# A change to a kernel

A Trainium2 kernel in Tile. Each change is traced through the code before it is run; then its result is given, and at the end why.

## The inputs

From the reference program:

~~~python
D_MODEL = 1024
BATCH = 1
SEQ = 1024
DEPTH = 2
CTX_LEN = 256
GRID_W = 64
N_MIXERS = 3
ROPE_BASE = 10000.0
EPS = 1e-6
BLOCK = 128
A_HEADS = 16
A_KV_HEADS = 4
A_GROUP = A_HEADS // A_KV_HEADS
A_HEAD_DIM = D_MODEL // A_HEADS
A_WIDTH = A_HEADS * A_HEAD_DIM
A_KV_WIDTH = A_KV_HEADS * A_HEAD_DIM
A_IN = 2 * A_WIDTH + 2 * A_KV_WIDTH
WINDOW = 128
B_HEADS = 16
B_NOPE = 64
B_ROPE = 32
B_V = 64
B_Q_LORA = D_MODEL // 2
B_KV_LORA = D_MODEL // 4
B_WIDTH = B_HEADS * B_V
B_IN = B_Q_LORA + B_KV_LORA + B_ROPE + B_WIDTH
C_INNER = 2 * D_MODEL
C_HEAD_DIM = 64
C_HEADS = C_INNER // C_HEAD_DIM
C_GROUPS = 4
C_HPG = C_HEADS // C_GROUPS
C_STATE = 128
C_CONV_K = 3
C_CHUNK = 128
C_CONV_DIM = C_INNER + 2 * C_GROUPS * C_STATE
C_IN = C_INNER + C_CONV_DIM + 2 * C_HEADS
DT_MIN = 1e-3
DT_MAX = 1e-1
kernel_name = "hybrid_interleaved_swa_mla_ssd_prefix_ctx"
F32 = jnp.float32
_drawn_inputs = setup_inputs
def setup_inputs(seed: int = 0) -> dict:
    key = jax.random.key(seed)
    ks = iter(jax.random.split(key, 40))
    def nrm(shape, scale):
        return jax.random.normal(next(ks), shape, jnp.float32) * scale
    def gain(shape):
        return 1.0 + nrm(shape, 0.05)
    D = D_MODEL
    n_a, n_b, n_c = (len(range(k, DEPTH, N_MIXERS)) for k in range(N_MIXERS))
    dt_cols = jnp.where(jnp.arange(C_IN) >= C_INNER + C_CONV_DIM, 0.1, 1.0).astype(jnp.float32)
    dt0 = jnp.exp(jax.random.uniform(next(ks), (n_c, 2, C_HEADS), jnp.float32, math.log(DT_MIN), math.log(DT_MAX)))
    a_init = jax.random.uniform(next(ks), (n_c, 2, C_HEADS), jnp.float32, 1.0, 16.0)
    return {
        "x": nrm((BATCH, SEQ, D), 1.0),
        "c": nrm((BATCH, D), 1.0),
        "ctx": nrm((BATCH, CTX_LEN, D), 1.0),
        "c_ctx": nrm((D,), 1.0),
        "ada_w": nrm((DEPTH, D, 3 * D), 0.5 * D ** -0.5),
        "ada_b": nrm((DEPTH, 3 * D), 0.02),
        "norm_g": gain((DEPTH, D)),
        "final_g": gain((D,)),
        "a_w_in": nrm((n_a, D, A_IN), D ** -0.5),
        "a_sink": nrm((n_a, A_HEADS), 1.0),
        "a_w_out": nrm((n_a, A_WIDTH, D), A_WIDTH ** -0.5),
        "b_w_in": nrm((n_b, D, B_IN), D ** -0.5),
        "b_q_norm": gain((n_b, B_Q_LORA)),
        "b_w_uq": nrm((n_b, B_Q_LORA, B_HEADS * (B_NOPE + B_ROPE)), B_Q_LORA ** -0.5),
        "b_kv_norm": gain((n_b, B_KV_LORA)),
        "b_w_ukv": nrm((n_b, B_KV_LORA, B_HEADS * (B_NOPE + B_V)), B_KV_LORA ** -0.5),
        "b_w_out": nrm((n_b, B_WIDTH, D), B_WIDTH ** -0.5),
        "c_w_in": nrm((n_c, D, C_IN), D ** -0.5) * dt_cols,
        "c_conv_w": nrm((n_c, C_CONV_K, C_CONV_DIM), C_CONV_K ** -0.5),
        "c_conv_b": nrm((n_c, C_CONV_DIM), 0.02),
        "c_dt_bias": dt0 + jnp.log(-jnp.expm1(-dt0)),
        "c_a_log": jnp.log(a_init),
        "c_d": 1.0 + nrm((n_c, C_HEADS), 0.1),
        "c_norm": gain((n_c, C_INNER)),
        "c_w_out": nrm((n_c, C_INNER, D), C_INNER ** -0.5),
    }
def setup_inputs(seed=0):
    import zlib
    import numpy as np
    out = dict(_drawn_inputs(seed))
    spreads = {}
    factors = {'ctx': 4.702,
     'ada_b': 8.0,
     'norm_g': 8.0,
     'a_sink': 8.0,
     'b_q_norm': 8.0,
     'b_w_uq': 4.357,
     'b_kv_norm': 8.0}
    for name, (base, spread) in spreads.items():
        noise = np.random.default_rng([zlib.crc32(name.encode()), seed]).standard_normal(out[name].shape)
        drawn = base * np.exp(spread * noise) if base else spread * noise
        out[name] = __import__('jax').numpy.asarray(drawn.astype(out[name].dtype))
    for name, factor in factors.items():
        out[name] = (out[name] * factor).astype(out[name].dtype)
    return out
~~~

## The kernel

This version passes the check below. Parts that the changes do not touch are left out, as marked.

~~~python
from contextlib import ExitStack
import numpy as np
import concourse.bass as bass
import concourse.tile as tile
from concourse import mybir
from concourse._compat import with_exitstack
F32 = mybir.dt.float32
F32R = mybir.dt.float32r
BF16 = mybir.dt.bfloat16
AF = mybir.ActivationFunctionType
ALU = mybir.AluOpType
AX = mybir.AxisListType
PSUM = bass.MemoryType.PSUM
DRAM = bass.MemoryType.DRAM
D = 1024
SEQ = 1024
CTX = 256
TOK = SEQ + CTX
NT = TOK // 128
NP = TOK // 256
EPS = 1e-6
KB = 256
R_KB = 152
F_KB = 67
NEG = -1e30
A_SCALE = 64 ** -0.5
B_SCALE = 96 ** -0.5
class Ring:
    def __init__(self, arena, offs_kb, words):
        self.bufs = [arena[:, int(o * KB) : int(o * KB) + words] for o in offs_kb]
        self.i = 0
    def next(self):
        b = self.bufs[self.i % len(self.bufs)]
        self.i += 1
        return b
def shp(ap, *dims):
    n = 1
    for d in dims:
        n *= d
    ap = ap[:, 0:n]
    if len(dims) == 1:
        return ap
    names = "abcdefg"[: len(dims)]
    kw = {c: d for c, d in zip(names[1:], dims[1:])}
    return ap.rearrange("p (" + " ".join(names) + ") -> p " + " ".join(names), **kw)
@with_exitstack
def kernel_body(ctx: ExitStack, tc: tile.TileContext, t, out, dbg=None):
    nc = tc.nc
    dbg = dbg or {}
    cpool = ctx.enter_context(tc.tile_pool(name="cpool", bufs=1))
    dpool = ctx.enter_context(tc.tile_pool(name="dpool", bufs=1, space=DRAM))
    ppool = ctx.enter_context(tc.tile_pool(name="ppool", bufs=1, space=PSUM))
    PB = ppool.tile([128, 8, 512], F32, name="PB")
    R = cpool.tile([128, R_KB * KB], F32R, name="arena_r")
    F = cpool.tile([128, F_KB * KB], F32, name="arena_f")
    ident = cpool.tile([128, 128], F32, name="ident")
    small = cpool.tile([128, 512], F32, name="small")
    krF = cpool.tile([128, NT, 32], F32, name="krF")
    q0_d = dpool.tile([4, 2, 2, 64, NT, 2, 128], F32, name="q0_d")
    g0_d = dpool.tile([8, 128, TOK], F32, name="g0_d")
    x1_d = dpool.tile([TOK, D], F32, name="x1_d")
    qn_d = dpool.tile([8, 128, 2, SEQ], F32, name="qn_d")
    qr_d = dpool.tile([4, 128, 2, SEQ], F32, name="qr_d")
    g1_d = dpool.tile([8, 128, SEQ], F32, name="g1_d")
    og_d = dpool.tile([8, 128, SEQ], F32, name="og_d")
    gate_d = dpool.tile([2, 2, D], F32, name="gate_d")
    load = nc.sync.dma_start
    load2 = nc.scalar.dma_start
    def r_at(kb, *dims):
        n = int(np.prod(dims))
        return shp(R[:, int(kb * KB) : int(kb * KB) + n], *dims)
    def f_at(kb, *dims):
        n = int(np.prod(dims))
        return shp(F[:, int(kb * KB) : int(kb * KB) + n], *dims)
    _so = [0]
    def sm(n):
        o = _so[0]
        _so[0] += n
        assert _so[0] <= 512
        return small[:, o : o + n]
    class Banks:
        def __init__(self, *banks):
            self.banks = banks
            self.i = 0
        def __call__(self):
            b = self.banks[self.i % len(self.banks)]
            self.i += 1
            if isinstance(b, int):
                return PB[:, b, :]
            return PB[:, b[0] : b[0] + 2, :].rearrange("p a b -> p (a b)")
    pss = Banks(0, 1, 2, 3, 4, 5)
    pst = Banks(6, 7)
    def split(hi, lo, src, lo_eng=None):
        nc.scalar.copy(hi, src)
        (lo_eng or nc.vector).tensor_sub(lo, src, hi.bitcast(F32))
    def mm3(o, a, b, first, last):
        (ah, al), (bh, bl) = a, b
        nc.tensor.matmul(o, ah, bh, start=first, stop=False)
        nc.tensor.matmul(o, al, bh, start=False, stop=False)
        nc.tensor.matmul(o, ah, bl, start=False, stop=last)
    cc = sm(16)
    load(out=cc, in_=t["cc"])
    sc = sm(16)
    nc.vector.memset(sc, 0.0)
    nc.scalar.activation(sc, sc, AF.Silu)
    nc.scalar.activation(sc, cc, AF.Silu)
    sc = shp(sc, 8, 2)
    mhalf = sm(1)
    nc.vector.memset(mhalf, -0.5)
    const = sm(2)
    nc.vector.memset(const[:, 0:1], 1.0)
    nc.vector.memset(const[:, 1:2], 0.0)
    adab = shp(sm(48), 2, 24)
    ng = shp(sm(16), 2, 8)
    nsink = sm(16)
    def load_small():
        load2(out=ident, in_=t["ident"])
        load2(out=adab, in_=t["adab_col"].rearrange("p (l j) -> p l j", l=2))
        load2(out=ng, in_=t["norm_g_col"].rearrange("p (l j) -> p l j", l=2))
        load2(out=nsink, in_=t["a_sink"].partition_broadcast(128))
        nc.vector.tensor_scalar_mul(nsink, nsink, -1.0)
    class AdaLN:
        def __init__(self, layer):
            self.layer = layer
            self.A = shp(sm(16), 8, 2)
            self.B = shp(sm(16), 8, 2)
        def set_cols(self, mt, what, h):
            l, j0 = self.layer, 8 * what + 4 * h
            bias = adab[:, l, j0 : j0 + 4].unsqueeze(2).to_broadcast([128, 4, 2])
            dst = (self.A if what else self.B)[:, 4 * h : 4 * h + 4]
            nc.vector.tensor_add(dst, mt, bias)
            if what:
                g = ng[:, l, 4 * h : 4 * h + 4].unsqueeze(2).to_broadcast([128, 4, 2])
                nc.vector.scalar_tensor_tensor(dst, dst, 1.0, g, ALU.add, ALU.mult)
    def norm_x(src, xr, junk):
        x = xr.next()
        load(out=x, in_=src)
        st = sm_ring()
        nc.scalar.activation(junk, x, AF.Square, accum_out=st[:, 0:1])
        nc.gpsimd.tensor_scalar(st[:, 1:2], st[:, 0:1], 1.0 / D, EPS, ALU.mult, ALU.add)
        nc.gpsimd.tensor_tensor(st[:, 2:3], st[:, 1:2], mhalf, ALU.pow)
        nc.vector.tensor_scalar_mul(x, x, st[:, 2:3])
        return x
    def turn_x(x, xt, j):
        for q in range(2):
            ps = shp(pst(), 4, 128)
            for c in range(4):
                nc.tensor.transpose(ps[:, c, :], x[:, (4 * q + c) * 128 : (4 * q + c + 1) * 128], ident)
            nc.scalar.copy(xt[:, 4 * q : 4 * q + 4, j * 128 : j * 128 + 128], ps)
    def build_x(p, src, xr, xtr, junk):
        xt = shp(xtr.next(), 8, 256)
        for j in range(2):
            turn_x(norm_x(src(2 * p + j), xr, junk), xt, j)
        return xt
    def build_h(p, xt, hT, A, B, fast=False, ks=range(8)):
        w = 1 if p == 0 else 0
        for k in ks:
            nc.vector.tensor_scalar(xt[:, k, :], xt[:, k, :], A[:, k, w : w + 1], B[:, k, w : w + 1], ALU.mult, ALU.add)
            if k % 2:
                hi = hT[:, 0, k - 1 : k + 1, :]
                nc.scalar.copy(hi, xt[:, k - 1 : k + 1, :])
                eng = nc.vector if fast or k % 4 == 1 else nc.gpsimd
                eng.tensor_sub(hT[:, 1, k - 1 : k + 1, :], xt[:, k - 1 : k + 1, :], hi.bitcast(F32))
    class SmallRing:
        def __init__(self, n, w):
            self.t = shp(sm(n * w), n, w)
            self.n = n
            self.i = 0
        def __call__(self):
            b = self.t[:, self.i % self.n, :]
            self.i += 1
            return b
    sm_ring = SmallRing(24, 4)
    sm_ring8 = SmallRing(6, 8)
    def load_w(dst, src, stage, nk, n, lo_eng=None, col0=0, k0=0):
        per = max(1, 512 // n)
        for k in range(k0, nk, per):
            st = shp(stage.next(), per, n)
            load(out=st, in_=src[k * 128 : (k + per) * 128, col0 : col0 + n].rearrange("(k p) n -> p k n", p=128))
            split(dst[:, 0, k : k + per, :], dst[:, 1, k : k + per, :], st, lo_eng or nc.gpsimd)
    def rope(o, u, cos, sin, nh, dim, tmp):
        hf = dim // 4
        nc.vector.tensor_mul(o, u, cos.unsqueeze(1).to_broadcast([128, nh, dim]))
        uv = u.rearrange("p h (a b c) -> p h a b c", a=2, b=2)
        sv = sin.rearrange("p (a b c) -> p a b c", a=2, b=2)
        tv = tmp.rearrange("p h (a b c) -> p h a b c", a=2, b=2)
        for b in range(2):
            nc.vector.tensor_mul(
                tv[:, :, :, b, :],
                uv[:, :, :, 1 - b, :],
                sv[:, :, b, :].unsqueeze(1).to_broadcast([128, nh, 2, hf]),
            )
        nc.gpsimd.tensor_add(o, o, tmp)
    hT = [r_at(16 * p, 2, 8, 256) for p in range(NP)]
    wst = [80, 96]
    kT = r_at(112, 4, TOK)
    V = r_at(132, NT, 4, 128)
    cosa = f_at(0, SEQ)
    sina = f_at(10, SEQ)
    stg = Ring(F, [4, 6, 8], 512)
    ev = Ring(F, [38, 40, 42, 44, 46], 512)
    qst = Ring(F, [34, 48], 1024)
    def src0(i):
        if i < 2:
            return t["ctx"][i * 128 : i * 128 + 128, :]
        return t["x"][(i - 2) * 128 : (i - 1) * 128, :]
# ... lines 207 to 211 left out
    def later(d, fn):
        due.append((item[0] + d, fn))
    def next_item():
        item[0] += 1
        todo = [x for x in due if x[0] <= item[0]]
        due[:] = [x for x in due if x[0] > item[0]]
        for _, fn in todo:
            fn()
    def fetch(bi, eng=nc.gpsimd):
        wt[bi] = r_at(wst[bi % 2], 2, 8, 256)
        src = w_in[:, blocks[bi] : blocks[bi] + 256].rearrange("(k p) n -> p k n", p=128)
        got = []
        def get(i):
            got.append(shp(stg.next(), 2, 256))
            load(out=got[i], in_=src[:, 2 * i : 2 * i + 2, :])
        def cut(i):
            ks = slice(2 * i, 2 * i + 2)
            split(wt[bi][:, 0, ks, :], wt[bi][:, 1, ks, :], got[i], eng)
        def second():
            cut(0)
            get(3)
            cut(1)
            cut(2)
        for i in range(3):
            get(i)
        later(1, second)
        later(2, lambda: cut(3))
    ada0 = AdaLN(0)
    ada1 = AdaLN(1)
    def ada_vec():
# ... lines 242 to 249 left out
        def fetch_piece(i):
            if i < len(pieces):
                a, cb, k = pieces[i]
                ws[i] = stage.next()
                load(out=ws[i], in_=t["ada_w"][a.layer, k * 128 : k * 128 + 128, cb * 512 : cb * 512 + 512])
# ... lines 255 to 279 left out
    def ada_sum(a, cb, accs, m):
        ps = pss()
        n = len(accs)
        for c in range(n):
            nc.tensor.matmul(ps[32 * c : 32 * c + 1], const[:, 0:1], accs[c], start=True, stop=True)
        for c in range(n):
            r = slice(32 * c, 32 * c + 1)
            if cb < 4:
                nc.scalar.copy(m[r], ps[r])
            else:
                nc.vector.tensor_add(m[r], ps[r], m[r])
        later(1, lambda: ada_end(a, cb, m, n))
    def ada_end(a, cb, m, n):
        if cb >= 4:
            for c in range(n):
                load(
                    out=gate_d[a.layer, c : c + 1, (cb - 4) * 512 : (cb - 4) * 512 + 512],
                    in_=m[32 * c : 32 * c + 1],
                )
            return
        mt = pst()[:, 0:132]
        for j in range(4):
            nc.tensor.transpose(mt[:, 33 * j : 33 * j + 33], m[0:33, j * 128 : j * 128 + 128], ident[0:33, 0:33])
        a.set_cols(shp(mt, 4, 33)[:, :, 0:33:32], cb // 2, cb % 2)
# ... lines 304 to 310 left out
        W, c0 = wt[bi], blocks[bi]
        ps = PB[:, 4, :] if (bi, gp) == (9, 0) else pss()
# ... lines 313 to 343 left out
                def store():
                    for cc in range(2):
                        dst = q0_d[c0 // 256, cc, :, :, 0:2].rearrange("e p t s n -> (e p) (t s n)")
                        load(out=dst, in_=q[:, cc].rearrange("p t s n -> p (t s n)"))
# ... lines 348 to 391 left out
    psv = Banks(5)
    def load_wo(Wo, src, ring, engs):
        i = 0
        for k in range(8):
            for c in range(2):
                st = ring.next()
                load(out=st, in_=src[k * 128 : k * 128 + 128, c * 512 : c * 512 + 512])
                cs = slice(c * 512, c * 512 + 512)
                split(Wo[k][:, 0, cs], Wo[k][:, 1, cs], st, engs[i % len(engs)])
                i += 1
    ORDER = (2, 0, 3, 1, 4, 5, 6, 7, 8, 9)
    class UnitA:
        def __init__(self, ti, g):
            self.ti, self.g = ti, g
            self.isx = ti >= 2
            self.k0, self.k1 = max(2, ti - 1), min(NT - 1, ti + 1)
            self.nloc = (self.k1 - self.k0 + 1) if self.isx else 0
            self.chunks = (list(range(self.k0, self.k1 + 1)) if self.isx else []) + [0, 1]
            self.m = len(self.chunks)
            self.nk = self.m * 128
            self.Ps = []
            self.PT = {}
        def prep_q(self):
            i = 4 * ORDER.index(self.ti) + self.g
            self.qT = qtb[i if i < 3 else 3 + i % 3]
            for b in range(2):
                for e in range(2):
                    load(
                        out=self.qT[64 * b : 64 * b + 64, e].bitcast(F32).rearrange("p c s n -> p c (s n)"),
                        in_=q0_d[self.g, :, e, :, self.ti].rearrange("c p s n -> p c (s n)"),
                    )
        def prep(self):
            ti, g = self.ti, self.g
            self.gt = shp(gr.next(), 2, 128)
            load(out=self.gt, in_=g0_d[2 * g : 2 * g + 2, :, ti * 128 : ti * 128 + 128].rearrange("c p n -> p c n"))
            self.mx, self.nm, self.den, self.esk = sm_ring(), sm_ring(), sm_ring(), sm_ring()
        def score(self, h, later=False):
            g, qT = self.g, self.qT
            P = Pr.next()
# ... lines 431 to 439 left out
            for i, (po, n, ko, mo) in enumerate(parts):
                S = pss3()[:, 0:n]
# ... lines 442 to 451 left out
        def exp(self, h):
            P, nm = self.Ps[h][:, 0 : self.nk], self.nm[:, h : h + 1]
            nc.scalar.activation(P, P, AF.Exp, bias=nm, scale=-1.0, accum_out=self.den[:, h : h + 1])
        def post(self):
            g, esk = self.g, self.esk
            nc.gpsimd.tensor_sub(esk, self.nm, nsink[:, 4 * g : 4 * g + 4])
            nc.scalar.activation(esk, esk, AF.Exp)
        def post2(self):
            den = self.den
            nc.gpsimd.tensor_add(den, den, self.esk)
            nc.vector.reciprocal(den, den)
            self.rb = rbr.next()
            nc.gpsimd.tensor_copy(shp(self.rb, 4, 64), den.unsqueeze(2).to_broadcast([128, 4, 64]))
        def T(self, ci):
            pt = shp(pst3(), 4, 128)
            for h in range(4):
                nc.tensor.transpose(pt[:, h, :], self.Ps[h][:, ci * 128 : ci * 128 + 128], ident)
            PT = shp(ptr.next(), 2, 512)
            split(shp(PT[:, 0], 4, 128), shp(PT[:, 1], 4, 128), pt)
            self.PT[ci] = PT
        def PV(self, ci):
            if ci == 0:
                self.pv = psv()
            PT = self.PT.pop(ci)
            for s in range(2):
                nc.tensor.matmul(
                    self.pv, V[:, self.chunks[ci], self.g, :], PT[:, s],
                    start=ci == 0 and s == 0, stop=ci == self.m - 1 and s == 1,
                )
        def fin(self, og):
            self.og = og
            pvv = self.pv.rearrange("p (j e q) -> p j e q", j=2, e=2)
            o, o2 = shp(or1.next(), 2, 128), shp(or2.next(), 2, 128)
            for e, a, b in ((0, 0, 64), (1, 64, 0)):
                nc.scalar.copy(o[a : a + 64], pvv[b : b + 64, :, e, :])
                nc.scalar.copy(o2[a : a + 64], pvv[a : a + 64, :, e, :])
            self.o, self.o2 = o, o2
        def fin2(self, fast=False):
# ... lines 490 to 492 left out
            for j in range(2):
                nc.tensor.transpose(rt[:, j, :], self.rb[:, j * 128 : j * 128 + 128], ident)
            rs = shp(rtr.next(), 2, 128)
            eng = nc.vector if fast else nc.gpsimd
            eng.tensor_add(o, o, o2)
            nc.vector.tensor_mul(rs, rt[:, 0:2, :], self.gt)
            eng.tensor_mul(o, o, rs)
            hi = og[:, 0, 2 * g : 2 * g + 2, :]
            eng.tensor_copy(hi, o)
            eng.tensor_sub(og[:, 1, 2 * g : 2 * g + 2, :], o, hi.bitcast(F32))
    def outproj(ti, og, last=False):
        x = xr0.next()
        load(out=x, in_=src0(ti))
# ... lines 506 to 510 left out
        ps = [None, None]
        for c, ka, kb in order:
            if ka == 0:
                ps[c] = PB[:, 0, :] if last and c else pso()
            for k in range(ka, kb):
                mm3(ps[c], [og[:, s, k, :] for s in range(2)], [Wo[k][:, s, cs[c]] for s in range(2)], k == 0, k == 7)
# ... lines 517 to 522 left out
        load(out=x1_d[ti * 128 : ti * 128 + 128, :], in_=x)
# ... lines 524 to 537 left out
                else:
                    nc.gpsimd.tensor_copy(Wo[k][:, 0, cs], st)
                    nc.gpsimd.tensor_sub(Wo[k][:, 1, cs], st, Wo[k][:, 0, cs].bitcast(F32))
                yield
    wo_fill = wo_load()
    order = [(bi, gp, c) for bi in range(1, 8) for gp in range(3) for c in range(2 if gp else 1)]
    order += [(bi, gp, c) for gp in (1, 2, 0) for bi in (8, 9) for c in range(2 if gp else 1)]
    rest = None
    FILL = {(8, 2, 0): 2, (8, 2, 1): 2, (9, 2, 1): 2, (8, 0, 0): 2}
    def steps(g, n=200):
        for _ in range(n):
            next(g, None)
    awr = Ring(F, [0, 4, 8, 12, 16, 20], 1024)
    XAT, XBT = (44, 48, 52, 44, 48), (24, 32, 40, 28, 36)
    hr = Ring(F, [60, 62, 56, 58], 512)
    am = f_at(64, 512)
    junk0, junk = PB[:, 3:5, :], shp(f_at(64, 512).bitcast(BF16), 2, 512)
    PAS = [PB[:, 6, :], PB[:, 4, :]]
    sel = sm(34)
    aw, xn, hs, w0, tbank = {}, {}, {}, {}, {}
    def ada_load(h, k):
        aw[h, k] = shp(awr.next(), 2, 512)
        src = t["ada_w"][0, k * 128 : k * 128 + 128, 0 : 2 * D].rearrange("p (a c) -> p a c", a=2)
        load(out=aw[h, k], in_=src[:, :, h * 512 : h * 512 + 512])
    def ada_mm(h, kk):
        for k in (2 * kk, 2 * kk + 1):
            for a in range(2):
                r = 64 * (k % 2) + 32 * a
                nc.tensor.matmul(PAS[h][r : r + 2], sc[:, k, :], aw[h, k][:, a, :], start=kk == 0, stop=kk == 3)
    def ada_copy(h):
        nc.scalar.copy(am[0:98], PAS[h][0:98])
    def ada_cols(h):
        for j in range(4):
            nc.tensor.matmul(
                PAS[h][:, 34 * j : 34 * j + 34], am[0:98, j * 128 : j * 128 + 128], sel[0:98], start=True, stop=True
            )
        m = shp(PAS[h], 4, 34)
        ada0.set_cols(m[:, :, 32:34], 1, h)
        ada0.set_cols(m[:, :, 0:2], 0, h)
    def x_load(p):
        xn[p] = [f_at(XAT[p], 2, 512), f_at(XBT[p], 2, 512), [sm_ring(), sm_ring()]]
        src = t["ctx"] if p == 0 else t["x"][(2 * p - 2) * 128 : 2 * p * 128, :]
        for h in range(2):
            load(out=xn[p][h], in_=src[:, h * 512 : h * 512 + 512].rearrange("(j p) c -> p j c", p=128))
    def square(p):
        d = (XAT[p] - XBT[p]) * KB
        both = F[:, XBT[p] * KB : XBT[p] * KB + 2 * d].rearrange("p (h n) -> p h n", h=2)
        for j in range(2):
            x = both[:, :, 512 * j : 512 * j + 512]
            nc.scalar.activation(junk0 if p < 2 else junk, x, AF.Square, accum_out=xn[p][2][0][:, j : j + 1])
    def norm(p):
        sq, st = xn[p][2]
        nc.vector.tensor_scalar(st[:, 0:2], sq[:, 0:2], 1.0 / D, EPS, ALU.mult, ALU.add)
        nc.gpsimd.tensor_tensor(st[:, 2:4], st[:, 0:2], mhalf.to_broadcast([128, 2]), ALU.pow)
    def scale(p, h, j, eng):
        x, r = xn[p][h][:, j], xn[p][2][1][:, 2 + j : 3 + j]
        if eng is nc.scalar:
            nc.scalar.activation(x, x, AF.Copy, scale=r)
        else:
            eng.tensor_scalar_mul(x, x, r)
    def turn(p, b, bank):
        tbank[p, b] = ps = shp(PB[:, bank, :], 2, 256)
        x = xn[p][b // 2]
        for kk in range(2):
            for j in range(2):
                c0 = (2 * (b % 2) + kk) * 128
                nc.tensor.transpose(ps[:, kk, j * 128 : j * 128 + 128], x[:, j, c0 : c0 + 128], ident)
    def h_part(p, b):
        w = 1 if p == 0 else 0
        ps, h = tbank[p, b], shp(hr.next(), 2, 256)
        for kk in range(2):
            k = 2 * b + kk
            sa, sb = ada0.A[:, k, w : w + 1], ada0.B[:, k, w : w + 1]
            nc.vector.tensor_scalar(h[:, kk], ps[:, kk], sa, sb, ALU.mult, ALU.add)
        ks = slice(2 * b, 2 * b + 2)
        nc.scalar.copy(hT[p][:, 0, ks, :], h)
        hs[p, b] = h
    def h_low(p, b, eng=nc.gpsimd):
        ks = slice(2 * b, 2 * b + 2)
        eng.tensor_sub(hT[p][:, 1, ks, :], hs[p, b], hT[p][:, 0, ks, :].bitcast(F32))
    def v_part(p, b):
        h, W = hT[p], wt[0]
        for j in range(2):
            js = slice(j * 128, j * 128 + 128)
            o = PB[:, p, j * 256 : j * 256 + 256]
            for k in (2 * b, 2 * b + 1):
                mm3(o, [h[:, s, k, js] for s in range(2)], [W[:, s, k, :] for s in range(2)], k == j == 0, j == 1 and k == 7)
    def v_out(p):
        o = PB[:, p, :].rearrange("p (j h d) -> p j h d", j=2, h=4)
        vs = V[:, 2 * p : 2 * p + 2]
        for j in range(2):
            nc.scalar.copy(vs[:, j, :, 0:64], o[:, j])
        for j in range(2):
            nc.vector.tensor_sub(vs[:, j, :, 64:128], o[:, j], vs[:, j, :, 0:64].bitcast(F32))
    wt[0] = r_at(wst[0], 2, 8, 256)
    def w0_load(i):
        w0[i] = f_at((56, 58, 52, 54)[i], 2, 256)
        load(out=w0[i], in_=w_in[256 * i : 256 * i + 256, 1280:1536].rearrange("(k p) n -> p k n", p=128))
    def w0_cut(i):
        hi, lo = (wt[0][:, s, 2 * i : 2 * i + 2, :] for s in range(2))
        (nc.scalar.copy if i < 2 else nc.gpsimd.tensor_copy)(hi, w0[i])
        nc.gpsimd.tensor_sub(lo, w0[i], hi.bitcast(F32))
    groups = [(p, 2 * h + b) for h in range(2) for p in range(NP) for b in range(2)]
    NG = len(groups)
    def ahead(i):
        if i < NG:
            turn(*groups[i], (5, 7)[i % 2])
            h_part(*groups[i])
            h_low(*groups[i], nc.vector if i % 2 and i > 9 else nc.gpsimd)
    opening = tc.manual_schedule()
    opening.__enter__()
    nc.vector.memset(PAS[0][0:98], 0.0)
    for k in range(6):
        ada_load(0, k)
    load_small()
    nc.vector.tensor_add(sel[0:98], ident[0:98, 0:34], ident[0:98, 64:98])
    ada_mm(0, 0)
    ada_load(0, 6)
    x_load(0)
    ada_load(0, 7)
    w0_load(0)
    w0_load(1)
    x_load(1)
    x_load(2)
    square(0)
    norm(0)
    for j in range(2):
        scale(0, 0, j, nc.vector)
    for kk in (1, 2):
        ada_mm(0, kk)
    ada_load(1, 0)
    ada_mm(0, 3)
    ada_copy(0)
    turn(0, 0, 5)
    turn(0, 1, 7)
    ada_cols(0)
    x_load(3)
    w0_cut(0)
    w0_cut(1)
    square(1)
    h_part(0, 0)
    norm(1)
    h_low(0, 0, nc.vector)
    h_part(0, 1)
    h_low(0, 1)
    for j in range(2):
        scale(1, 0, j, nc.vector)
    nc.vector.memset(PAS[1][0:98], 0.0)
    for k in range(1, 6):
        ada_load(1, k)
    for g in range(NG):
        p, b = groups[g]
        if g in (0, 1, 4):
            square({0: 2, 1: 3, 4: 4}[g])
        if g >= 4:
            ahead(g + 2)
        v_part(p, b)
        if g < 4:
            ahead(g + 2)
        if g in (0, 2, 4):
            norm(g // 2 + 2)
        if g in (1, 3, 5):
            for j in range(2):
                scale((g + 3) // 2, 0, j, nc.vector)
        if g == 1:
            x_load(4)
        if 3 <= g < 7:
            ada_mm(1, g - 3)
        if g == 3:
            for k in (6, 7):
                ada_load(1, k)
            w0_load(2)
            w0_load(3)
        if 5 <= g < 5 + NP:
            for j in range(2):
                scale(g - 5, 1, j, nc.scalar)
        if g in (6, 7):
            w0_cut(g - 4)
        if g == 6:
            ada_copy(1)
        if g == 7:
            ada_cols(1)
            next_item()
            fetch(1)
        if b == 3:
            v_out(p)
        if g in (12, 14, 16):
            next_item()
        if g == 14:
            load(out=cosa, in_=t["cos_a"])
            load(out=sina, in_=t["sin_a"])
    opening.__exit__(None, None, None)
    started = {0, 1}
    in_order = tc.manual_schedule()
    in_order.__enter__()
    for bi, gp, c in order:
        next_item()
        if bi + 1 < 10 and bi + 1 not in started:
            started.add(bi + 1)
            fetch(bi + 1)
        steps(ada_steps, 1 if gp and blocks[bi] < 1536 else 2)
        if (bi, gp, c) == (8, 2, 1):
            for u in units[0:3]:
                u.prep_q()
        if (bi, gp, c) == (9, 2, 0):
            load(out=mask, in_=t["mask"])
        if (bi, gp, c) == (9, 2, 1):
            units[0].prep()
            units[1].prep()
        if gp == 0 and bi >= 8:
            for h in range(2):
                units[0].score(2 * (bi - 8) + h, True)
        if (bi, gp) == (9, 0):
            for h in range(4):
# ... lines 752 to 756 left out
        for _ in range(FILL.get((bi, gp, c), 0)):
            next(wo_fill, None)
    while due:
        next_item()
    in_order.__exit__(None, None, None)
    units[1].score(0)
    units[1].score(1)
    tq = iter([(u, c) for u in units for c in range(u.m)])
    def next_T():
        n = next(tq, None)
        if n:
            n[0].T(n[1])
    for _ in range(2):
# ... lines 770 to 773 left out
    for ui, u in enumerate(units):
        for _ in range((0, 3, 3, 2)[ui] if ui < 4 else 0):
# ... lines 776 to 788 left out
        for ci in range(u.m):
# ... lines 790 to 799 left out
            i = u.g * u.m + ci - 1
            if u.m == 2 and i > 0 and done < -(-8 * i // steps):
                next(filler, None)
                done += 1
# ... lines 804 to 809 left out
            if nnu:
                for h, at0 in enumerate((max(0, u.m - 3), u.m - 1)):
                    if ci == at0:
                        nnu.score(h)
            while i > 0 and done < -(-8 * i // steps):
                next(filler, None)
                done += 1
        u.fin(og)
        fins.append(u.fin2)
        if u.g == 3:
            for _ in filler:
                pass
            filler = outproj(u.ti, og, last=nu is None)
    units[-1].fin2(fast=True)
    last_outproj = filler
    pst = Banks(6, 7)
# ... lines 826 to 828 left out
    cqT = [r_at(64, 4, SEQ), r_at(134, 4, SEQ)]
    cosb = f_at(0, 8, 32)
    sinb = f_at(1, 8, 32)
    qn = f_at(8, 512)
    kvn = f_at(10, 256)
    junk = f_at(34.5, 512).bitcast(BF16)
    stg = Ring(F, [30, 32.25, 49.5], 576)
    xr = Ring(F, [22, 26, 45], 1024)
# ... lines 837 to 840 left out
    def src1(i):
        return x1_d[i * 128 : i * 128 + 128, :]
# ... lines 843 to 846 left out
    wt1 = {}
    def fetch1(bi, eng=None):
        kind, c0, n = blocks1[bi]
        nk = 4 if kind[0] == "q" else 8
        wt1[bi] = r_at(wst1[bi], 2, nk, n)
        load_w(wt1[bi], t["b_w_uq"] if kind[0] == "q" else w_in1, stg, nk, n, lo_eng=eng, col0=c0)
    def rstd(ps, n, st):
        nc.scalar.activation(junk[:, 0:n], ps, AF.Square, accum_out=st[:, 0:1])
        nc.gpsimd.tensor_scalar(st[:, 1:2], st[:, 0:1], 1.0 / n, EPS, ALU.mult, ALU.add)
        nc.gpsimd.tensor_tensor(st[:, 2:3], st[:, 1:2], mhalf, ALU.pow)
        return st[:, 2:3]
# ... lines 858 to 864 left out
    for _ in last_outproj:
# ... lines 866 to 871 left out
    def flush(n=0):
        while len(pend) > n:
            pend.pop(0)()
    def kv_tile(ti):
        p, j = ti // 2, ti % 2
        W = wt1[0]
        ps = pss()
# ... lines 879 to 896 left out
        def rest():
            pt = pst()
            for c in range(2):
                nc.tensor.transpose(pt[:, c * 128 : c * 128 + 128], e[:, c * 128 : c * 128 + 128], ident)
            ts = slice(ti * 128, ti * 128 + 128)
            split(ckvT[:, 0, :, ts], ckvT[:, 1, :, ts], shp(pt[:, 0:256], 2, 128))
# ... lines 903 to 907 left out
        ps = pss()
# ... lines 909 to 920 left out
        def rest():
            pt = shp(pst(), 4, 128)
            for c in range(4):
                nc.tensor.transpose(pt[:, c, :], e[:, c * 128 : c * 128 + 128], ident)
            ts = slice(ti * 128, ti * 128 + 128)
            split(cqT[0][:, :, ts], cqT[1][:, :, ts], pt)
        pend.append(rest)
    swap1 = [i ^ 8 for i in range(32)]
    def qr_tile(c, half):
        W = wt1[3]
        ts = slice(half * 512, half * 512 + 512)
        ps = pss()
# ... lines 933 to 942 left out
        def rest():
            q = shp(qst.next(), 2, 512)
            split(q[:, 0].bitcast(F32R), q[:, 1].bitcast(F32R), a)
            load(out=qr_d[c, :, :, ts], in_=q)
        pend.append(rest)
    def qn_tile(bi, pair, half):
        W = wt1[bi]
        c = pair % 4
        ts = slice(half * 512, half * 512 + 512)
        ps = pss()
# ... lines 953 to 959 left out
        load(out=qn_d[pair, :, :, ts], in_=q)
# ... lines 961 to 967 left out
    def g_tile(bi, gp, c, ps=None):
        c0 = blocks1[bi][1]
        W = wt1[bi]
        ps = pss() if ps is None else ps
# ... lines 972 to 989 left out
    def g_whole(bi, gp, c):
        for _ in g_tile(bi, gp, c):
            pass
# ... lines 993 to 1038 left out
    NU = 16
    Vq = f_at(34, NT, 4, 64)
    kTb = [r_at(o, 2, TOK) for o in (0, 10)]
    KR = r_at(20, 2, TOK)
# ... lines 1043 to 1048 left out
    KEYB = ((0, 512), (512, 512), (1024, 256))
    PIECES = [[(0, 0)], [(0, 1)], [(1, 0)], [(1, 1)], [(0, 2), (1, 2)]]
    CUT = 3
# ... lines 1052 to 1060 left out
    HALF = [slice(64 * e, 64 * e + 64) for e in range(2)]
    repr_ = Ring(F, [10, 12, 14], 512)
    def make_kr():
        for c0, cn in ((0, 4), (4, 4), (8, 2)):
# ... lines 1065 to 1103 left out
    class UnitB:
        def __init__(self, i):
            self.i, self.pair, self.half = i, i // 2, i % 2
            self.ts = slice(self.half * 512, self.half * 512 + 512)
            self.kt = kTb[self.pair % 2]
            self.q = qbufs[i if i < 2 else 2 + i % 2]
            self.mx, self.mxp = mxr[i % 2], mxpr[i % 2]
            self.acc = accr.next()
            self.E = {}
        def prep(self):
            q = self.q.bitcast(F32)
            load(out=q[:, 0:2], in_=qn_d[self.pair, :, :, self.ts])
            for e in range(2):
                r = 32 * ((2 * self.pair + e) % 4)
                src = qr_d[self.pair // 2, r : r + 32, :, self.ts]
                load(out=q[64 * e : 64 * e + 32, 2:4], in_=src[:, 0:1].to_broadcast([32, 2, 512]))
                load(out=q[64 * e + 32 : 64 * e + 64, 2], in_=src[:, 1])
        def top(self, piece, banks=None):
# ... lines 1122 to 1131 left out
            for e, bank in enumerate(banks):
                if len(piece) == 1:
                    nc.vector.reduce_max(self.mxp[:, e, b : b + 1, i], bank[:, 0:n], AX.X)
                else:
                    nc.vector.reduce_max(self.mxp[:, e, b : b + 2, i], shp(bank, 2, 256), AX.X)
        def turn(self, bank):
            nc.vector.reduce_max(shp(self.mx, 2, 64)[:, :, 32:36], self.mxp, AX.X, negate=True)
            self.pm = bank
            for r in HALF:
                nc.tensor.matmul(self.pm[r, 0:128], self.mx[:, r], ident, start=True, stop=True)
        def shift(self):
            for r in (slice(32, 36), slice(96, 100)):
                nc.vector.tensor_tensor(
                    shp(self.q[r, 3], 4, 128), self.pm[r, 0:128].unsqueeze(1).to_broadcast([4, 4, 128]),
                    ident[r, r].unsqueeze(2).to_broadcast([4, 4, 128]), ALU.mult,
                )
        def score(self, c, i0=0, i1=5):
            q, kt = self.q, self.kt
            cs = slice(c * 128, c * 128 + 128)
            b = self.bank(c)
            terms = ((kt, 0, 0, 64), (kt, 0, 1, 64), (kt, 1, 0, 64), (KR, 0, 2, 64), (KR, 1, 3, 36))
            for i in range(i0, i1):
                k, s, sq, n = terms[i]
                for e in range(2):
                    r = slice(64 * e, 64 * e + n)
                    nc.tensor.matmul(PB[:, b + e, :], k[r, s, cs], q[r, sq], start=i == 0, stop=i == 4)
            if i1 == 5 and (c < NT - 1 or self.i == NU - 1):
                self.exp(c)
        def bank(self, c):
            return (5, 3, 0)[c % 3] if self.i == NU - 1 else 3 + 2 * ((c + self.i) % 2)
        def exp(self, c):
            b = self.bank(c)
            E = self.E[c] = shp(Er.next(), 2, 512)
            nc.scalar.activation(E, PB[:, b : b + 2, :], AF.Exp)
            acc = shp(self.acc, 2, 512)
            eng = nc.vector if self.i == NU - 1 else nc.gpsimd
            if c == 1:
                eng.tensor_add(acc, self.E[0], E)
            elif c:
                eng.tensor_add(acc, acc, E)
        def PV(self, c0, c1):
            for c in range(c0, c1):
                E = self.E.pop(c)
                for e, r in enumerate(HALF):
                    h = (2 * self.pair + e) % 4
                    nc.tensor.matmul(PB[r, 7, :], Vq[:, c, h, :], E[:, e], start=c == 0, stop=c == NT - 1)
        def fin(self):
            self.o = otr.next()
            nc.scalar.copy(self.o, PB[:, 7, :])
            self.gt = glr.next().bitcast(F32)
            load(out=self.gt, in_=g1_d[self.pair, :, self.ts])
        def fin2(self, bank):
            acc = shp(self.acc, 2, 512)
            for e, r in enumerate(HALF):
                nc.tensor.matmul(bank[r, :], ones, acc[:, e], start=True, stop=True)
            self.rec = recb if self.i < NU - 1 else self.acc[:, 0:512]
            nc.scalar.copy(self.rec, bank)
        def inv(self, j):
            js = slice(256 * j, 256 * j + 256)
            nc.vector.reciprocal(self.rec[:, js], self.rec[:, js])
        def gate(self, c0=0, c1=512):
            cs = slice(c0, c1)
            for f in (self.gt, self.rec):
                nc.gpsimd.tensor_mul(self.o[:, cs], self.o[:, cs], f[:, cs])
            t0 = self.ts.start
            load(out=og_d[self.pair, :, t0 + c0 : t0 + c1], in_=self.o[:, cs])
# ... lines 1198 to 1219 left out
    def fetch_out(ti):
        o = shp(ogl.next(), 8, 128)
        load(out=o.bitcast(F32), in_=og_d[:, :, ti * 128 : ti * 128 + 128].rearrange("c p n -> p c n"))
        x = xr1.next().bitcast(F32)
        load(out=x, in_=x1_d[256 + ti * 128 : 384 + ti * 128, :])
        return o, x
    def cut_out(f):
        o, x = f
        og = shp(ogr1.next(), 2, 8, 128)
        for h in range(2):
            hs = slice(4 * h, 4 * h + 4)
            split(og[:, 0, hs], og[:, 1, hs], o[:, hs].bitcast(F32))
        return og, x
# ... lines 1233 to 1293 left out
    for _ in make_K(0):
# ... lines 1295 to 1368 left out
_OUT = (1, SEQ, D)
def _rope_tables(dim):
    f = np.float32
    nf = dim // 4
    inv = (f(10000.0) ** (-np.arange(nf, dtype=f) / f(nf))).astype(f)
    row = np.repeat(np.arange(SEQ // 64), 64).astype(f)
    col = (np.arange(SEQ) % 64).astype(f)
    ar = row[:, None] * inv
    ac = col[:, None] * inv
    ang = np.concatenate([ar, ar, ac, ac], axis=-1)
    sign = np.concatenate([-np.ones(nf, f), np.ones(nf, f)] * 2)
    return np.cos(ang).astype(f), (np.sin(ang) * sign).astype(f)
def _arrays(a):
# ... lines 1382 to 1392 left out
    r = {
# ... lines 1394 to 1410 left out
        "cos_a": np.tile(cos_a.T, (2, 1)),
        "sin_a": np.tile(sin_a.T, (2, 1)),
        "cos_b": tab(cos_b),
        "sin_b": tab(sin_b),
        "cos_q": np.tile(cos_b.T, (4, 1)),
        "sin_q": np.tile(sin_b.T, (4, 1)),
# ... lines 1417 to 1420 left out
def kernel(**inputs):
# ... lines 1422 to 1425 left out
    t = {
        k: nc.dram_tensor(k, v.shape, mybir.dt.from_np(v.dtype), kind="ExternalInput").ap() for k, v in arrays.items()
    }
    out = nc.dram_tensor("out", (SEQ, D), F32, kind="ExternalOutput").ap()
# ... lines 1430 to 1434 left out
~~~

## The check

Each version is built for the chip and then run in the instruction-level simulator with its race detector on. The run must end, and the outputs must be finite and agree with the reference within bounds. A version can fail by a data race, a semaphore race, a deadlock, NaN or inf, wrong values, a read of memory that it has not written, or a refusal by the build. The simulator fills memory that was never written with NaN and refuses most reads of bytes that still belong to an earlier tile. Tile gives a tile its slot at its first write; tiles of one tag take their slots in the order in which the code first writes them, while other ready work may be reordered; a deadlock over slots is found when the kernel is built.

## Change 1, to the kernel above

~~~diff
--- before.py
+++ after.py
@@ -124,13 +124,14 @@
             self.layer = layer
             self.A = shp(sm(16), 8, 2)
             self.B = shp(sm(16), 8, 2)
-        def set_cols(self, mt, what, h):
-            l, j0 = self.layer, 8 * what + 4 * h
-            bias = adab[:, l, j0 : j0 + 4].unsqueeze(2).to_broadcast([128, 4, 2])
-            dst = (self.A if what else self.B)[:, 4 * h : 4 * h + 4]
+        def set_cols(self, mt, what, h, n=4):
+            l, k0 = self.layer, n * h
+            j0 = 8 * what + k0
+            bias = adab[:, l, j0 : j0 + n].unsqueeze(2).to_broadcast([128, n, 2])
+            dst = (self.A if what else self.B)[:, k0 : k0 + n]
             nc.vector.tensor_add(dst, mt, bias)
             if what:
-                g = ng[:, l, 4 * h : 4 * h + 4].unsqueeze(2).to_broadcast([128, 4, 2])
+                g = ng[:, l, k0 : k0 + n].unsqueeze(2).to_broadcast([128, n, 2])
                 nc.vector.scalar_tensor_tensor(dst, dst, 1.0, g, ALU.add, ALU.mult)
     def norm_x(src, xr, junk):
         x = xr.next()
@@ -547,61 +548,58 @@
     def steps(g, n=200):
         for _ in range(n):
             next(g, None)
-    awr = Ring(F, [0, 4, 8, 12, 16, 20], 1024)
-    XAT, XBT = (44, 48, 52, 44, 48), (24, 32, 40, 28, 36)
-    hr = Ring(F, [60, 62, 56, 58], 512)
-    am = f_at(64, 512)
-    junk0, junk = PB[:, 3:5, :], shp(f_at(64, 512).bitcast(BF16), 2, 512)
-    PAS = [PB[:, 6, :], PB[:, 4, :]]
+    awr = Ring(F, [0, 10, 14, 18], 1024)
+    hr = Ring(F, [62, 64], 512)
+    am = f_at(66, 256)
+    PA = PB[:, 6, :]
     sel = sm(34)
     aw, xn, hs, w0, tbank = {}, {}, {}, {}, {}
-    def ada_load(h, k):
-        aw[h, k] = shp(awr.next(), 2, 512)
-        src = t["ada_w"][0, k * 128 : k * 128 + 128, 0 : 2 * D].rearrange("p (a c) -> p a c", a=2)
-        load(out=aw[h, k], in_=src[:, :, h * 512 : h * 512 + 512])
-    def ada_mm(h, kk):
-        for k in (2 * kk, 2 * kk + 1):
+    def ada_load(q, kk):
+        aw[q, kk] = shp(awr.next(), 2, 2, 256)
+        src = t["ada_w"][0, kk * 256 : kk * 256 + 256, 0 : 2 * D].rearrange("(k p) (a c) -> p k a c", p=128, a=2)
+        for a in range(2):
+            load(out=aw[q, kk][:, :, a], in_=src[:, :, a, q * 256 : q * 256 + 256])
+    def ada_mm(q, kk):
+        for k in range(2):
             for a in range(2):
-                r = 64 * (k % 2) + 32 * a
-                nc.tensor.matmul(PAS[h][r : r + 2], sc[:, k, :], aw[h, k][:, a, :], start=kk == 0, stop=kk == 3)
-    def ada_copy(h):
-        nc.scalar.copy(am[0:98], PAS[h][0:98])
-    def ada_cols(h):
-        for j in range(4):
-            nc.tensor.matmul(
-                PAS[h][:, 34 * j : 34 * j + 34], am[0:98, j * 128 : j * 128 + 128], sel[0:98], start=True, stop=True
-            )
-        m = shp(PAS[h], 4, 34)
-        ada0.set_cols(m[:, :, 32:34], 1, h)
-        ada0.set_cols(m[:, :, 0:2], 0, h)
+                r = 64 * k + 32 * a
+                nc.tensor.matmul(
+                    PA[r : r + 2, 0:256], sc[:, 2 * kk + k, :], aw[q, kk][:, k, a], start=kk == 0, stop=kk == 3
+                )
+    def ada_copy():
+        nc.scalar.copy(am[0:98], PA[0:98, 0:256])
+    def ada_cols(q):
+        for j in range(2):
+            o = PA[:, 256 + 34 * j : 290 + 34 * j]
+            nc.tensor.matmul(o, am[0:98, j * 128 : j * 128 + 128], sel[0:98], start=True, stop=True)
+        m = shp(PA[:, 256:512], 2, 34)
+        ada0.set_cols(m[:, :, 32:34], 1, q, 2)
+        ada0.set_cols(m[:, :, 0:2], 0, q, 2)
     def x_load(p):
-        xn[p] = [f_at(XAT[p], 2, 512), f_at(XBT[p], 2, 512), [sm_ring(), sm_ring()]]
+        xn[p] = [f_at(22 + 8 * p, 2, 1024), sm_ring(), sm_ring()]
         src = t["ctx"] if p == 0 else t["x"][(2 * p - 2) * 128 : 2 * p * 128, :]
-        for h in range(2):
-            load(out=xn[p][h], in_=src[:, h * 512 : h * 512 + 512].rearrange("(j p) c -> p j c", p=128))
+        for j in range(2):
+            load(out=xn[p][0][:, j], in_=src[j * 128 : j * 128 + 128, :])
     def square(p):
-        d = (XAT[p] - XBT[p]) * KB
-        both = F[:, XBT[p] * KB : XBT[p] * KB + 2 * d].rearrange("p (h n) -> p h n", h=2)
+        junk = V[:, 8:10].rearrange("p a b c -> p (a b c)") if p == 4 else PB[:, 3:5, :].rearrange("p a b -> p (a b)")
         for j in range(2):
-            x = both[:, :, 512 * j : 512 * j + 512]
-            nc.scalar.activation(junk0 if p < 2 else junk, x, AF.Square, accum_out=xn[p][2][0][:, j : j + 1])
+            nc.scalar.activation(junk, xn[p][0][:, j], AF.Square, accum_out=xn[p][1][:, j : j + 1])
     def norm(p):
-        sq, st = xn[p][2]
+        _, sq, st = xn[p]
         nc.vector.tensor_scalar(st[:, 0:2], sq[:, 0:2], 1.0 / D, EPS, ALU.mult, ALU.add)
         nc.gpsimd.tensor_tensor(st[:, 2:4], st[:, 0:2], mhalf.to_broadcast([128, 2]), ALU.pow)
-    def scale(p, h, j, eng):
-        x, r = xn[p][h][:, j], xn[p][2][1][:, 2 + j : 3 + j]
+    def scale(p, j, eng):
+        x, r = xn[p][0][:, j], xn[p][2][:, 2 + j : 3 + j]
         if eng is nc.scalar:
             nc.scalar.activation(x, x, AF.Copy, scale=r)
         else:
             eng.tensor_scalar_mul(x, x, r)
     def turn(p, b, bank):
         tbank[p, b] = ps = shp(PB[:, bank, :], 2, 256)
-        x = xn[p][b // 2]
         for kk in range(2):
             for j in range(2):
-                c0 = (2 * (b % 2) + kk) * 128
-                nc.tensor.transpose(ps[:, kk, j * 128 : j * 128 + 128], x[:, j, c0 : c0 + 128], ident)
+                c0 = (2 * b + kk) * 128
+                nc.tensor.transpose(ps[:, kk, j * 128 : j * 128 + 128], xn[p][0][:, j, c0 : c0 + 128], ident)
     def h_part(p, b):
         w = 1 if p == 0 else 0
         ps, h = tbank[p, b], shp(hr.next(), 2, 256)
@@ -631,101 +629,107 @@
             nc.vector.tensor_sub(vs[:, j, :, 64:128], o[:, j], vs[:, j, :, 0:64].bitcast(F32))
     wt[0] = r_at(wst[0], 2, 8, 256)
     def w0_load(i):
-        w0[i] = f_at((56, 58, 52, 54)[i], 2, 256)
+        w0[i] = f_at((58, 60, 4, 6)[i], 2, 256)
         load(out=w0[i], in_=w_in[256 * i : 256 * i + 256, 1280:1536].rearrange("(k p) n -> p k n", p=128))
     def w0_cut(i):
         hi, lo = (wt[0][:, s, 2 * i : 2 * i + 2, :] for s in range(2))
-        (nc.scalar.copy if i < 2 else nc.gpsimd.tensor_copy)(hi, w0[i])
+        nc.scalar.copy(hi, w0[i])
         nc.gpsimd.tensor_sub(lo, w0[i], hi.bitcast(F32))
-    groups = [(p, 2 * h + b) for h in range(2) for p in range(NP) for b in range(2)]
+    groups = [(p, q) for ps in (range(3), range(3, 5)) for q in range(2) for p in ps]
+    groups += [(p, q) for q in range(2, 4) for p in range(NP)]
     NG = len(groups)
-    def ahead(i):
+    def make(i):
         if i < NG:
             turn(*groups[i], (5, 7)[i % 2])
             h_part(*groups[i])
-            h_low(*groups[i], nc.vector if i % 2 and i > 9 else nc.gpsimd)
+        if i - 1 < NG:
+            h_low(*groups[i - 1], nc.vector if i % 2 else nc.gpsimd)
     opening = tc.manual_schedule()
     opening.__enter__()
-    nc.vector.memset(PAS[0][0:98], 0.0)
-    for k in range(6):
-        ada_load(0, k)
+    nc.vector.memset(PA[0:98], 0.0)
+    x_load(0)
     load_small()
+    w0_load(0)
+    for kk in range(4):
+        ada_load(0, kk)
     nc.vector.tensor_add(sel[0:98], ident[0:98, 0:34], ident[0:98, 64:98])
-    ada_mm(0, 0)
-    ada_load(0, 6)
-    x_load(0)
-    ada_load(0, 7)
-    w0_load(0)
-    w0_load(1)
     x_load(1)
     x_load(2)
     square(0)
     norm(0)
+    w0_cut(0)
     for j in range(2):
-        scale(0, 0, j, nc.vector)
-    for kk in (1, 2):
+        scale(0, j, nc.vector)
+    for kk in range(3):
         ada_mm(0, kk)
-    ada_load(1, 0)
+    turn(0, 0, 5)
     ada_mm(0, 3)
-    ada_copy(0)
-    turn(0, 0, 5)
-    turn(0, 1, 7)
+    ada_copy()
     ada_cols(0)
+    for kk in range(3):
+        ada_load(1, kk)
+    w0_load(1)
+    ada_load(1, 3)
     x_load(3)
-    w0_cut(0)
-    w0_cut(1)
+    w0_load(2)
+    w0_load(3)
+    h_part(0, 0)
+    h_low(0, 0, nc.vector)
     square(1)
-    h_part(0, 0)
     norm(1)
-    h_low(0, 0, nc.vector)
-    h_part(0, 1)
-    h_low(0, 1)
     for j in range(2):
-        scale(1, 0, j, nc.vector)
-    nc.vector.memset(PAS[1][0:98], 0.0)
-    for k in range(1, 6):
-        ada_load(1, k)
-    for g in range(NG):
-        p, b = groups[g]
-        if g in (0, 1, 4):
-            square({0: 2, 1: 3, 4: 4}[g])
-        if g >= 4:
-            ahead(g + 2)
-        v_part(p, b)
-        if g < 4:
-            ahead(g + 2)
-        if g in (0, 2, 4):
-            norm(g // 2 + 2)
-        if g in (1, 3, 5):
+        scale(1, j, nc.vector)
+    turn(1, 0, 7)
+    h_part(1, 0)
+    for i in range(NG):
+        p, q = groups[i]
+        if i == 0:
+            v_part(p, q)
+            square(2)
+            norm(2)
             for j in range(2):
-                scale((g + 3) // 2, 0, j, nc.vector)
-        if g == 1:
+                scale(2, j, nc.vector)
+        make(i + 2)
+        if i:
+            v_part(p, q)
+        if i == 0:
+            w0_cut(1)
+            for kk in range(4):
+                ada_mm(1, kk)
+            ada_copy()
+            ada_cols(1)
             x_load(4)
-        if 3 <= g < 7:
-            ada_mm(1, g - 3)
-        if g == 3:
-            for k in (6, 7):
-                ada_load(1, k)
-            w0_load(2)
-            w0_load(3)
-        if 5 <= g < 5 + NP:
+            for kk in range(4):
+                ada_load(2, kk)
+        if i in (1, 3):
+            square(i // 2 + 3)
+            norm(i // 2 + 3)
+        if i in (2, 4):
             for j in range(2):
-                scale(g - 5, 1, j, nc.scalar)
-        if g in (6, 7):
-            w0_cut(g - 4)
-        if g == 6:
-            ada_copy(1)
-        if g == 7:
-            ada_cols(1)
-            next_item()
+                scale(i // 2 + 2, j, nc.vector)
+        if i == 3:
+            w0_cut(2)
+            w0_cut(3)
+        if i in (4, 5, 6, 7):
+            ada_mm(2, i - 4)
+        if i == 7:
+            ada_copy()
+            ada_cols(2)
+            for kk in range(4):
+                ada_load(3, kk)
+        if i == 9:
             fetch(1)
-        if b == 3:
-            v_out(p)
-        if g in (12, 14, 16):
-            next_item()
-        if g == 14:
+        if i in (9, 10, 11, 12):
+            ada_mm(3, i - 9)
+        if i == 12:
+            ada_copy()
+            ada_cols(3)
             load(out=cosa, in_=t["cos_a"])
             load(out=sina, in_=t["sin_a"])
+        if q == 3:
+            v_out(p)
+        if i in (12, 14, 16):
+            next_item()
     opening.__exit__(None, None, None)
     started = {0, 1}
     in_order = tc.manual_schedule()
~~~

### Trace

1. Hunks in order.
 - `set_cols` gains `n=4`, with `k0 = n * h`, `j0 = 8 * what + k0`. It touches `adab`, `ng`, `A` and `B`.
 - Arena F in the opening is laid out anew: `awr` has four 4 KiB slots at 0, 10, 14, 18; `hr` has two at 62, 64; `am` is 256 words at 66.
 - The ada sum works in quarters (q = 0..3) on bank 6 only: accumulators in columns 0:256, turned columns in 256:324.
 - `x_load` writes whole rows at 22+8p. `square` puts junk in banks 3-4, or in V[:, 8:10] for p = 4. `scale` covers whole rows.
 - `w0` moves to 58, 60, 4, 6, and all its high parts are cut on ScalarE.
 - `groups` is reordered, `ahead` becomes `make` with `h_low` one group late, and the opening sequence is rewritten. One `next_item()` goes.

2. `set_cols`. The old style call `a.set_cols(..., cb // 2, cb % 2)` keeps n = 4: k0 = 4h and j0 = 8·what+4h, as before. With n = 2 and q = 3, k0 = 6, dst is columns 6:8 of 8, and for what = 1 j0 = 14 of 24. `m[:, :, 32:34]` is [128,2,2], as are bias and dst. Shapes agree.

3. Space in F, in KiB. awr 0-4, 10-22; w0[2], w0[3] 4-8; x0 22-30, x1 30-38, x2 38-46, x3 46-54, x4 54-62; w0[0] 58-60, w0[1] 60-62; hr 62-66; am 66-67. The last word is 66·256+256 = 17152 = 67·256, exactly the arena. The only overlap inside the opening is x4 with w0[0] and w0[1]. `w0_cut(0)` runs before the loop, and at i = 0 `w0_cut(1)` is written before `x_load(4)`. Both readers precede the overwrite, so it is a tracked write-after-read.

4. `ada_load`. `"(k p) (a c) -> p k a c"` with p=128, a=2 on a 256 by 2048 slice gives [128,2,2,1024]. For each a, `src[:, :, a, q*256:...]` is [128,2,256], equal to `aw[q, kk][:, :, a]`. `shp(..., 2, 2, 256)` takes 1024 words. Row block 2kk+k meets `sc[:, 2 * kk + k, :]`. Correct.

5. Do ring slots get overwritten before use? Loads (0,0..3) fill slots 0..3. (1,0..3) come after ada_mm(0,0..3). (2,·) are issued at i = 0 after the four `ada_mm(1, kk)`. (3,·) come at i = 7 after `ada_mm(2, 3)`. `cosa` (0-4) and `sina` (10-14) load at i = 12, after `ada_mm(3, 3)` in that trip. Every overwrite follows its last reader.

6. Bank 6. `memset(PA[0:98])` zeroes all 512 columns. `ada_mm` writes rows r, r+1 for r = 0, 32, 64, 96, columns 0:256, with start at kk = 0. The Trainium skill's PSUM page says a starting matmul clears bits over the bank and the quadrants written, not data; each r has its own quadrant, so four open groups do not clear each other. kk = 1..3 then accumulate.
 Could `ada_cols`, which starts in all four quadrants of that bank, break an open group? ada_cols(0) follows ada_mm(0,3); ada_cols(1) sits between quarter 1 and quarter 2; ada_cols(2) is at i = 7, with quarter 3 starting at i = 9; ada_cols(3) is at i = 12 after ada_mm(3,3). No group is open.
 Is a second memset needed? Rows 2..31 and the like in columns 0:256 are never written: matmul output names only two rows, and the inactive partitions keep their data. `ada_cols` writes 256:290 and 290:324. The zeros survive all four `ada_copy` calls, so 0·sel stays 0.

7. Who else uses bank 6 in the opening? `turn` uses 5 and 7, `v_part` banks 0..4. The callbacks of `fetch(1)` only copy, subtract and load. `pst` is not called by any printed opening line. Closed.

8. `sel` sums rows c and c+64: columns 0:2 give a = 0 (shift), 32:34 give a = 1 (scale). These go to what = 0 and what = 1. Chunk j of quarter q is channel block 2q+j, which is k0+j. Right.

9. Square. For p = 0..3 junk lies in banks 3-4, as a [128,1024] view matching x. Does it hit an accumulator? square(2) is at i = 0, square(3) at i = 1 (1//2+3). Groups by index: 0 (0,0), 1 (1,0), 2 (2,0), 3 (0,1), 4 (1,1), 5 (2,1), 6 (3,0), 7 (4,0), 8 (3,1), 9 (4,1), 10-14 q = 2, 15-19 q = 3. Bank 3 first accumulates at i = 6. square(4) at i = 3 writes V[:, 8:10] = 1024 words inside V; only `v_out(4)` at i = 19 writes it next, covering 0:64 and 64:128 of every head. The operand is SBUF, legal for ScalarE, and `accum_out` remains F32.

10. Is any x turned before it is scaled? turn(0,0) and turn(1,0) follow their scales. make(2) at i = 0 follows scale(2). scale(3) is at i = 2, make(6) = (3,0) at i = 4. scale(4) is at the end of i = 4, make(7) = (4,0) at i = 5. Each row is scaled once, over all 1024 columns, after both squares.

11. A and B before `h_part`. q = 1 is first used by make(3) at i = 1, ada_cols(1) at i = 0. q = 2: make(10) at i = 8, ada_cols(2) at i = 7. q = 3: make(15) at i = 13, ada_cols(3) at i = 12. The margins are one trip each, but the order holds.

12. Delayed low parts. h_low(0) is explicit. make(i+2) does h_low of group i+1, so at i = 0 low(1) is made, and v_part(1) comes in trip 1. At i = 10, low(11) is made and low(10) dates from trip 9. At i = 18, make(20) skips the turn but 19 < 20, so h_low(19) runs; at i = 19 make(21) does nothing and v_part(4,3) reads a complete hT.
 With two `hr` slots, h_part(2) rewrites slot 62 after low(0), and h_part(3) rewrites 64 after low(1), which make(2) issued. Never three live.

13. `v_part` order: for p = 0 q runs at i = 0, 3, 10, 15, ascending. Start occurs only at k = j = 0, j = 1 then meets cleared bits and overwrites, later k accumulate. `v_out` runs for q == 3, i = 15..19. Other banks written in between do not touch these bits.

14. Weights: w0_cut(1) is in trip 0 and first read at i = 3; cuts 2, 3 are in trip 3, first read at i = 10 and i = 15. `fetch(1)` at i = 9 writes 4-10, after those cuts. The `next_item()` calls at 12 and 14 run `second` (get(3) after cut(0)) and cut(3); the removed call at g = 7 had nothing due from the printed lines. wt[1] is complete before the loop over `order`.

15. Deadlock: every wait in steps 3, 5, 12 and 14 points to something written earlier, so in-order queues cannot form a cycle. The first reads of `sel`, `ident`, `adab` and `ng` follow `load_small()`.

16. Left out: ada_vec, wo_load, lines 207-211 and others; whether one of them names `junk`, `PAS` or `awr` cannot be seen. The printed later `junk` is assigned anew before block 1.

17. Forecast: no fault follows from the printed lines. The riskiest new access is the reuse of bank 6 for accumulators and turned columns without a second memset, closed by the disjoint ranges `PA[r : r + 2, 0:256]` and `PA[:, 256 + 34 * j : 290 + 34 * j]` and by the order of `ada_cols`. A pass is expected.

Verdict before the run: it passes the check (chance of passing: 88 in 100).

### Result

The version passed the check.

## Why change 1 passed

A near version read memory that it had not written, or went out of bounds:

~~~text
RuntimeError: Attempt to read data for sbuf tensor small_67 (id: 9) accessed memory that's uninitialized
~~~

From that version to this one:

~~~diff
--- before.py
+++ after.py
@@ -702,16 +702,16 @@
             for kk in range(4):
                 ada_load(2, kk)
+        if i in (1, 3):
+            square(i // 2 + 3)
+            norm(i // 2 + 3)
         if i in (2, 4):
-            square(i // 2 + 2)
-            norm(i // 2 + 2)
-        if i in (3, 5):
             for j in range(2):
-                scale((i + 3) // 2, j, nc.vector)
+                scale(i // 2 + 2, j, nc.vector)
         if i == 3:
             w0_cut(2)
             w0_cut(3)
-        if i in (5, 6, 7, 8):
-            ada_mm(2, i - 5)
-        if i == 8:
+        if i in (4, 5, 6, 7):
+            ada_mm(2, i - 4)
+        if i == 7:
             ada_copy()
             ada_cols(2)
@@ -720,7 +720,7 @@
         if i == 9:
             fetch(1)
-        if i in (10, 11, 12, 13):
-            ada_mm(3, i - 10)
-        if i == 13:
+        if i in (9, 10, 11, 12):
+            ada_mm(3, i - 9)
+        if i == 12:
             ada_copy()
             ada_cols(3)
~~~

Most fragile is the order inside the last loop. Trip i calls `make(i + 2)` near its top, and its `h_part` reads `ada0.A[:, k, w : w + 1]` and the B column. Group 10 is (0, 2), made in trip 8, so columns 4:6 must exist by the end of trip 7. `if i == 7:` with `ada_cols(2)` does that. Group 15 is (0, 3), made in trip 13, and `ada_cols(3)` stands under `if i == 12:`.

The near version had `if i == 8:` and `if i == 13:`. Both come after the `make` call of the same trip, so `h_part(0, 2)` read A and B columns that nothing had written. A and B are slices of `small`, and the message names `small_67` as uninitialized. It does not name the instruction; the columns of quarter 2 are the likely ones, as the first such read.

The near version also scaled x4 in trip 5, after `make(7)` had turned group 7, (4, 0), in that trip. That would give unscaled data in that block rather than an unwritten read; its effect is not shown, since the run reports only the unwritten read. Here `scale(4, ...)` runs in trip 4.

The rule is from the code: in program order the writer must precede the reader, for Tile orders a read only behind writes already traced.

On a chip. No chip run of this version is shown, and a pass in the simulator leaves that open.

The trace in hindsight. The forecast was right. Step 11 decided it: quarters 2 and 3 are ready one trip before `make(10)` and `make(15)`, the margin that the near version lacked. Step 10 closed the scale of x4 with the same margin. Step 3 is false where it says "The only overlap inside the opening is x4 with w0[0] and w0[1]": `cosa` (0-4) and `sina` (10-14) reuse two `awr` slots, and the `stg` slots of `fetch(1)` at 4, 6, 8 cover w0[2] and w0[3]. Steps 5 and 14 order these. Step 17 ranked bank 6 as riskiest; the near run points to step 11's margins. Step 16 rested on left-out lines, and the pass settles that doubt for the simulator, as it does the missing second memset of step 6.

To carry over. When a software-pipelined loop is rearranged, compute for each stage the first trip whose look-ahead call reads its result, and check that the writer stands earlier than that call, not merely in the same trip.
